# A change to a kernel

A Trainium2 kernel in Tile. Each change is traced through the code before it is run; then its result is given, and at the end why.

## The inputs

From the reference program:

~~~python
D_MODEL = 1024
BATCH = 1
SEQ = 512
DEPTH = 1
N_HEADS_A = 8
N_KV_HEADS_A = 2
HEAD_DIM_A = 64
IDX_HEADS = 8
IDX_DIM = 64
TOPK_MAX = 256
Q_BLOCK = 128
CONV_CH = 512
CONV_WIDTH = 31
N_MEM = 256
MEM_HEADS = 4
MEM_HEAD_DIM = 128
N_BRANCHES = 3
N_GROUPS = 4
EXPERTS_PER_GROUP = 8
N_EXPERTS = N_GROUPS * EXPERTS_PER_GROUP
TOP_K_INNER = 2
D_FF_EXPERT = 256
ROPE_THETA = 10000.0
EPS = 1e-6
SPLIT_SIZES = (
    N_HEADS_A * HEAD_DIM_A,
    N_KV_HEADS_A * HEAD_DIM_A,
    N_KV_HEADS_A * HEAD_DIM_A,
    IDX_HEADS * IDX_DIM,
    IDX_DIM,
    IDX_HEADS,
    2 * CONV_CH,
    MEM_HEADS * MEM_HEAD_DIM,
    N_BRANCHES * D_MODEL,
)
IN_COLS = sum(SPLIT_SIZES)
kernel_name = "hybrid_dsa_conformer_memory_hiermoe"
_drawn_inputs = setup_inputs
def setup_inputs(seed: int = 0) -> dict:
    key = jax.random.key(seed)
    ks = jax.random.split(key, 28)
    f32 = jnp.float32
    L = DEPTH
    def nrm(k, shape, fan_in):
        return jax.random.normal(k, shape, f32) * (fan_in ** -0.5)
    def gain(k, shape):
        return 1.0 + 0.05 * jax.random.normal(k, shape, f32)
    def small(k, shape, s):
        return s * jax.random.normal(k, shape, f32)
    return {
        "x": jax.random.normal(ks[0], (BATCH, SEQ, D_MODEL), f32),
        "mem": jax.random.normal(ks[1], (BATCH, N_MEM, D_MODEL), f32),
        "g_mix": gain(ks[2], (L, D_MODEL)),
        "w_in": nrm(ks[3], (L, D_MODEL, IN_COLS), D_MODEL),
        "b_gate": small(ks[4], (L, N_BRANCHES * D_MODEL), 0.02),
        "g_qa": gain(ks[5], (L, HEAD_DIM_A)),
        "g_ka": gain(ks[6], (L, HEAD_DIM_A)),
        "g_idx_k": gain(ks[7], (L, IDX_DIM)),
        "conv_w": nrm(ks[8], (L, CONV_WIDTH, 1, CONV_CH), CONV_WIDTH),
        "conv_b": small(ks[9], (L, CONV_CH), 0.02),
        "ln_g": gain(ks[10], (L, CONV_CH)),
        "ln_b": small(ks[11], (L, CONV_CH), 0.02),
        "g_mem": gain(ks[12], (L, D_MODEL)),
        "w_mem_kv": nrm(ks[13], (L, D_MODEL, 2 * MEM_HEADS * MEM_HEAD_DIM), D_MODEL),
        "g_qm": gain(ks[14], (L, MEM_HEAD_DIM)),
        "g_km": gain(ks[15], (L, MEM_HEAD_DIM)),
        "w_br_a": nrm(ks[16], (L, N_HEADS_A * HEAD_DIM_A, D_MODEL), N_HEADS_A * HEAD_DIM_A),
        "w_br_b": nrm(ks[17], (L, CONV_CH, D_MODEL), CONV_CH),
        "w_br_m": nrm(ks[18], (L, MEM_HEADS * MEM_HEAD_DIM, D_MODEL), MEM_HEADS * MEM_HEAD_DIM),
        "w_o": nrm(ks[19], (L, D_MODEL, D_MODEL), D_MODEL),
        "g_ffn": gain(ks[20], (L, D_MODEL)),
        "w_rg": nrm(ks[21], (L, D_MODEL, N_GROUPS), D_MODEL),
        "b_rg": small(ks[22], (L, N_GROUPS), 0.01),
        "w_re": nrm(ks[23], (L, D_MODEL, N_EXPERTS), D_MODEL),
        "b_re": small(ks[24], (L, N_EXPERTS), 0.01),
        "w_up": nrm(ks[25], (L, N_EXPERTS, D_MODEL, 2 * D_FF_EXPERT), D_MODEL),
        "w_down": nrm(ks[26], (L, N_EXPERTS, D_FF_EXPERT, D_MODEL), D_FF_EXPERT),
    }
def setup_inputs(seed=0):
    import zlib
    import numpy as np
    out = dict(_drawn_inputs(seed))
    spreads = {}
    factors = {'b_gate': 6.985,
     'g_qa': 3.334,
     'g_ka': 4.107,
     'ln_b': 11.698,
     'g_mem': 3.831,
     'g_qm': 5.763,
     'g_km': 5.743,
     'b_rg': 10.811,
     'b_re': 14.3,
     'conv_b': 6.149,
     'ln_g': 4.329,
     'g_ffn': 3.533}
    for name, (base, spread) in spreads.items():
        noise = np.random.default_rng([zlib.crc32(name.encode()), seed]).standard_normal(out[name].shape)
        drawn = base * np.exp(spread * noise) if base else spread * noise
        out[name] = __import__('jax').numpy.asarray(drawn.astype(out[name].dtype))
    for name, factor in factors.items():
        out[name] = (out[name] * factor).astype(out[name].dtype)
    return out
~~~

## The kernel

This version passes the check below. Parts that the changes do not touch are left out, as marked.

~~~python
from contextlib import ExitStack
import numpy as np
import concourse.bass as bass
import concourse.tile as tile
from concourse import mybir
F32 = mybir.dt.float32
F32R = mybir.dt.float32r
F16 = mybir.dt.float16
BF16 = mybir.dt.bfloat16
I32 = mybir.dt.int32
U32 = mybir.dt.uint32
AF = mybir.ActivationFunctionType
ALU = mybir.AluOpType
AX = mybir.AxisListType
PSUM = bass.MemoryType.PSUM
DRAM = bass.MemoryType.DRAM
P = 128
D = 1024
S = 512
NT = S // P
KD = D // P
NH = 8
HD = 64
CC = 512
CW = 31
NM = 256
MH = 4
NG = 4
EPG = 8
NE = 32
FF = 256
NW = NE // 2
CAP = 64
EPS = 1e-6
BIG = 1.0e30
GONE = -3.0e38
NPRE = 4
JX = 9
def pair(j):
    e = (j // EPG) * 2 * EPG + j % EPG
    return e, e + EPG
TURN = list(range(NPRE, NW)) + list(range(NPRE))
TURN.insert(TURN.index(JX) + 2, NW)
EARLY = [e for j in TURN[:NPRE] for e in pair(j)]
ENGS = (mybir.EngineType.Pool, mybir.EngineType.Activation, mybir.EngineType.PE,
        mybir.EngineType.DVE, mybir.EngineType.SP)
C_OFF = {}
_n = 0
for _name, _w in (("ones", P), ("iota", P), ("iota32", NE), ("far", 1), ("rows", 6), ("pri", NG), ("tok", NT), ("tie", NE), ("grp", NE), ("late", NE),
                  ("ident", P), ("tri", P), ("diag", P), ("cos", NT * 32), ("sin", NT * 32)):
    C_OFF[_name] = (_n, _n + _w)
    _n += _w
C_KEEP = C_OFF["ident"][0]
C_COLS = _n
S_OFF = {}
_n = 0
for _name, _w in (("g_mix", KD), ("g_mem", KD), ("b_gate", 24), ("conv_b", 4), ("ln_g", 4), ("ln_b", 4),
                  ("g_qm", 1), ("g_km", 1), ("conv_w", 4 * CW), ("g_qa", HD), ("g_k", 3 * HD),
                  ("g_ffn", KD), ("b_r", 36), ("w_r", KD * 36), ("pad", 1)):
    S_OFF[_name] = (_n, _n + _w)
    _n += _w
S_COLS = _n
W_KEYS = ([(n, c) for c in range(4) for n in ("cg", "ca", "qm")] + [(n, k) for n in ("kv", "wo") for k in range(KD)]
          + [("pj", b, c) for b in range(3) for c in range(4)] + [("gt", b, c) for b in range(3) for c in range(8)]
          + [("rkv", i) for i in range(3)] + [(n, i) for n in ("rqi", "rqa") for i in range(4)])
RING = 3
SPLIT = 3
NFREE = 3
NREST = 5
POOLED = 12 + NREST + 8
SLOTS = (["wn"] * NFREE + ["w3"] * 6 + ["w1"] * 6 + ["wx"] * NREST + ["ot"] * 4 + ["mg"] * 4
         + ["w"] * RING + ["wh", "wl", "xc", "wh", "wl", "wh", "wl"] + ["hw"] * 3 + ["hx"] * 2 + ["xc", "wg", "s5"])
AHEAD = 10
CONV_LOW = 1500
TOPK_LOW = 900
def build(nc, tc, I, O, dbg=None):
    V, A, G, T, SY = nc.vector, nc.scalar, nc.gpsimd, nc.tensor, nc.sync
    es = ExitStack()
    with es:
        cpool = es.enter_context(tc.tile_pool(name="cpool", bufs=1))
        wpool = es.enter_context(tc.tile_pool(name="wpool", bufs=RING))
        spool = es.enter_context(tc.tile_pool(name="spool", bufs=SPLIT))
        mpool = es.enter_context(tc.tile_pool(name="mpool", bufs=1))
        dpool = es.enter_context(tc.tile_pool(name="dpool", bufs=1, space=DRAM))
        h2d = dpool.tile([S, D], F32, name="h2d")
        def mark(label):
            if dbg and hasattr(dbg, "mark"):
                dbg.mark(label)
        xt0 = [mpool.tile([P, D], F32, name=f"x{t}", tag="mg", bufs=4) for t in range(NT)]
        p1a, p1b, pps = ExitStack(), ExitStack(), ExitStack()
        hp = es.enter_context(tc.tile_pool(name="hp", bufs=1, side="right"))
        bp = p1b.enter_context(tc.tile_pool(name="bp", bufs=1, side="right"))
        gp = p1a.enter_context(tc.tile_pool(name="gp", bufs=1))
        cst = cpool.tile([P, C_KEEP], F32, name="cst")
        csg = gp.tile([P, C_COLS - C_KEEP], F32, name="csg")
        sm = gp.tile([P, S_COLS], F32, name="sm")
        A.dma_start(sm[:, 0:2 * KD], I["sm"][:, 0:2 * KD])
        C = {k: cst[:, a:b] if b <= C_KEEP else csg[:, a - C_KEEP:b - C_KEEP] for k, (a, b) in C_OFF.items()}
        Q = {k: sm[:, a:b] for k, (a, b) in S_OFF.items()}
        ident = C["ident"]
        identr = cpool.tile([P, P], F32R, name="identr")
        tri16 = cpool.tile([P, 2 * P], BF16, name="tri16")
        nhalf = cpool.tile([P, 16], F32, name="nhalf")
        G.memset(nhalf, -0.5)
        def small(name, n, dt=F32, tag="small", bufs=16):
            return cpool.tile([P, n], dt, name=name, tag=tag, bufs=bufs)
        def split_into(wh, wl, w):
            A.copy(wh, w)
            V.tensor_sub(wl, w, wh.bitcast(F32))
        def raw_w(*key):
            w = wpool.tile([P, 1024], F32, name="w", tag="w")
            SY.dma_start(w, I["wp"][W_KEYS.index(key)])
            return w
        def split_w(w, n=1024):
            wh = spool.tile([P, 1024], F32R, name="wh", tag="wh")
            wl = spool.tile([P, 1024], F32R, name="wl", tag="wl")
            split_into(wh[:, :n], wl[:, :n], w[:, :n])
            return wh, wl
        def next_w(*key, n=1024):
            return split_w(raw_w(*key), n)
        def rsqrt(out, src, mul, add):
            V.tensor_scalar(out, src, mul, add, op0=ALU.mult, op1=ALU.add)
            G.tensor_tensor(out, out, nhalf[:, :out.shape[1]], op=ALU.pow)
        def evac_split(hi, lo, ps, scale=None):
            if scale is None:
                A.copy(hi, ps)
                V.tensor_sub(lo, ps, hi.bitcast(F32))
            else:
                A.activation(hi, ps, AF.Copy, scale=scale)
                V.scalar_tensor_tensor(lo, ps, scale, hi.bitcast(F32), op0=ALU.mult, op1=ALU.subtract)
        def mm3(ps, ah, al, bh, bl, first, last):
            T.matmul(ps, ah, bh, start=first, stop=False)
            T.matmul(ps, ah, bl, start=False, stop=False)
            T.matmul(ps, al, bh, start=False, stop=last)
        pp = pps.enter_context(tc.tile_pool(name="pp", bufs=1, space=PSUM))
        def mmt(name="mm"):
            return pp.tile([P, 512], F32, name=name, tag="mm", bufs=3)
        def pvt(name="pv"):
            return pp.tile([P, 512], F32, name=name, tag="pv", bufs=1)
        def sct(name="sc"):
            return pp.tile([P, 512], F32, name=name, tag="sc", bufs=2)
        def trt(dt=F32):
            return pp.tile([P, 512], dt, name="tr", tag="tr", bufs=2)
        BUFS = dict(A=8, B=8, gt=8, y=4, pt=5, ph=2, pl=2, ms=4)
        def g2(tag, name, dt=F32, shape=(P, 512)):
            pool = bp if tag in ("A", "B") else gp
            return pool.tile(list(shape), dt, name=name, tag=tag, bufs=BUFS[tag])
        def h_pairs(name):
            hi, lo = [], []
            for k in range(KD):
                if k >= 3:
                    x2 = hp.tile([P, 1024], F32R, name=f"{name}{k}", tag="hw" if k < 6 else "hx", bufs=3 if k < 6 else 2)
                    hi.append(x2[:, 0:512])
                    lo.append(x2[:, 512:1024])
                    continue
                tags = ("xh", "xl") if k < 2 else ("th", "ah")
                hi.append(hp.tile([P, 512], F32R, name=f"{name}h{k}", tag=tags[0], bufs=2 if k < 2 else 1))
                lo.append(hp.tile([P, 512], F32R, name=f"{name}l{k}", tag=tags[1], bufs=2 if k < 2 else 1))
            return hi, lo
        def ot_pair(name):
            return [[hp.tile([P, 2, S], F32R, name=f"{name}{v}{i}", tag="ot", bufs=4) for i in range(2)] for v in "hl"]
        conv_w = gp.tile([P, 4 * CW], F32, name="conv_wh")
        bgate = cpool.tile([P, 24], F32, name="bgate")
        gcol = cpool.tile([P, KD], F32, name="gcol")
        lng = gp.tile([P, 8], F32, name="lng")
        gqk = gp.tile([P, 1], F32, name="gqk")
        b_r = cpool.tile([P, 36], F32, name="b_r")
        gwr = cpool.tile([P, KD * 36], F32, name="gwr")
        def rope_tables(g, name):
            t = gp.tile([P, NT, 4, 32], F32, name=name)
            cos = C["cos"].rearrange("p (t d) -> p t d", t=NT)
            sin = C["sin"].rearrange("p (t d) -> p t d", t=NT)
            g1 = g[:, None, 0:32].to_broadcast([P, NT, 32])
            g2_ = g[:, None, 32:64].to_broadcast([P, NT, 32])
            V.tensor_mul(t[:, :, 0, :], cos, g1)
            V.tensor_mul(t[:, :, 1, :], sin, g2_)
            V.tensor_mul(t[:, :, 2, :], cos, g2_)
            V.tensor_mul(t[:, :, 3, :], sin, g1)
            return t
        def sum_sq(ss, xt, on_act, tag="ms"):
            junk = g2(tag, "junk", BF16, (P, D))
            if on_act:
                A.activation(junk, xt, AF.Square, accum_out=ss)
            else:
                V.tensor_tensor_reduce(junk, xt, xt, scale=1.0, scalar=0.0, op0=ALU.mult, op1=ALU.add, accum_out=ss)
        mark("mem kv")
        kv_raw = [raw_w("kv", 0)]
        mx = [hp.tile([P, D], F32, name=f"m{i}", tag=("hx", "hw")[i // 2], bufs=2 + i // 2) for i in range(4)]
# ... lines 189 to 200 left out
        def transpose_x():
            for k in range(KD):
                ps = (trt if k % 2 == 0 else sct)()
                for t in range(NT):
                    T.transpose(ps[:, t * P:(t + 1) * P], xn[2 * t + k // 4][:, (k % 4) * P:(k % 4 + 1) * P], ident)
                evac_split(hh[k], hl[k], ps, Q["g_mix"][:, k:k + 1])
        kvp = [[mmt("kv00"), mmt("kv01")], [mmt("kv10"), pvt("kv11")]]
        xn, rm = [], []
        for k in range(KD):
# ... lines 210 to 224 left out
            for m in range(2):
                o = (k % 2) * 256 + m * P
                ah, al = mh[k // 2][:, o:o + P], ml[k // 2][:, o:o + P]
                for n in range(2):
                    mm3(kvp[m][n], ah, al, wh[:, n * 512:(n + 1) * 512], wl[:, n * 512:(n + 1) * 512],
                        k == 0, k == KD - 1)
        SY.dma_start(sm[:, 2 * KD:], I["sm"][:, 2 * KD:])
# ... lines 232 to 261 left out
        def cm_unit(ps, wh, wl, rh=None, rl=None, parts=1):
            rh, rl = rh or hh, rl or hl
            n = len(rh)
            for i in range(parts):
                for a, b in ((wh, rh), (wl, rh), (wh, rl)):
                    for k in range(i * n // parts, (i + 1) * n // parts):
                        T.matmul(ps, a[:, k * P:(k + 1) * P], b[k], start=(a is wh and b is rh and k == 0),
                                 stop=(b is rl and k == n - 1))
        mark("conv")
        U = [gp.tile([P, CW - 1 + S], F32, name=f"u{c}", tag="u", bufs=4) for c in range(4)]
        Y = [None] * 4
        def conv_tap(c, j):
            w = conv_w[:, c * CW + j:c * CW + j + 1]
            if j == 0:
                Y[c] = g2("y", f"y{c}")
                V.tensor_scalar(Y[c], U[c][:, 0:S], w, Q["conv_b"][:, c:c + 1], op0=ALU.mult, op1=ALU.add)
            else:
                V.scalar_tensor_tensor(Y[c], U[c][:, j:j + S], w, Y[c], op0=ALU.mult, op1=ALU.add)
        for c in range(4):
            ps = mmt()
            cm_unit(ps, *next_w("cg", c))
            if c == 0:
                V.tensor_scalar_mul(conv_w, Q["conv_w"], 0.5)
            th = g2("gt", "th")
            A.activation(th, ps, AF.Tanh, scale=0.5)
# ... lines 287 to 298 left out
        V.tensor_copy(tri16[:, P:2 * P], C["ones"])
# ... lines 300 to 307 left out
        QM, PM = {}, {}
# ... lines 309 to 348 left out
        def mem_s2(h):
            pts = PM.pop(h)
            pv = pvt("pvm")
            for b in range(2):
                ps = trt()
                for t in range(NT):
                    o = (t % 2) * 256 + b * P
                    T.transpose(ps[:, t * P:(t + 1) * P], pts[t // 2][:, o:o + P], ident)
                ph, pl = g2("ph", "pmh", F32R), g2("pl", "pml", F32R)
                evac_split(ph, pl, ps)
                mm3(pv, vmh[b][:, h * P:(h + 1) * P], vml[b][:, h * P:(h + 1) * P], ph, pl, b == 0, b == 1)
            evac_split(omh[h // 2][:, h % 2, :], oml[h // 2][:, h % 2, :], pv)
        def gate_unit(b, c):
            ps = mmt("gate")
            cm_unit(ps, *next_w("gt", b, c))
            t = g2("gt", "gt")
            A.activation(t, ps, AF.Tanh, scale=0.5, bias=bgate[:, b * 8 + c:b * 8 + c + 1])
            return t
        MG = [None] * 4
        def merged(c):
            if MG[c // 2] is None:
                MG[c // 2] = mpool.tile([P, 1024], F32, name=f"mg{c // 2}", tag="mg", bufs=4)
            return MG[c // 2][:, (c % 2) * 512:(c % 2 + 1) * 512]
# ... lines 372 to 405 left out
        for i in range(NFREE):
            w = cpool.tile([P, 1024], F32, name="we", tag="wn", bufs=NFREE)
# ... lines 408 to 448 left out
        wix = gp.tile([P, 32], F32, name="wix")
# ... lines 450 to 502 left out
        QI = {}
# ... lines 504 to 509 left out
        def idx_scores(t):
            n = (t + 1) * P
            sc = gp.tile([P, CW - 1 + S], F32, name=f"score{t}", tag="u", bufs=4)[:, 0:n]
# ... lines 513 to 524 left out
            V.tensor_add(sc[:, t * P:n], sc[:, t * P:n], C["diag"])
# ... lines 526 to 528 left out
        def topk(t):
            with tc.high_priority(offset=-TOPK_LOW):
                for r in range(16):
                    v8 = small(f"v8{t}", 8, tag="v8", bufs=4)
                    V.max(v8, sel[t])
                    V.match_replace(sel[t], v8, sel[t], GONE)
                V.tensor_scalar(sel[t], sel[t], GONE * 0.5, -BIG, op0=ALU.is_gt, op1=ALU.mult)
# ... lines 536 to 541 left out
        rsa = gp.tile([P, 32], F32, name="rsa")
        raws = tm_group(512, 2, range(NT), "rqa")
        QA = {}
# ... lines 545 to 586 left out
        PA = {}
# ... lines 588 to 654 left out
        ea = es.enter_context(tc.tile_pool(name="ea", bufs=1, reuse_waits="tile"))
        rp = es.enter_context(tc.tile_pool(name="rp", bufs=1, side="right", reuse_waits="tile"))
        at_pos = {}
        def expert_at(e):
            return nc.values_load(ordi[0:1, e:e + 1], engines=(mybir.EngineType.SP,), min_val=0, max_val=NE - 1,
                                  skip_runtime_bounds_check_because="an index of 32 values")
        def chunk(e, c):
            if e in EARLY:
                return I["we"][e, c]
            if e not in at_pos:
                at_pos[e] = expert_at(e)
            return I["we"][bass.ds(at_pos[e], 1), c].rearrange("o p n -> (o p) n")
# ... lines 667 to 677 left out
        slots = SLOTS
        bufs = {tag: slots.count(tag) for tag in slots}
        fetched = list(first_we)
        def fetch(count, behind=None):
            for n in range(len(fetched), min(len(fetched) + count, len(seq))):
                tag = slots[n % len(slots)]
                w = pools[tag].tile([P, 1024], F32, name="we", tag=tag, bufs=bufs[tag])
                if behind is not None and tag in ("ot", "mg", "s5"):
                    G.tensor_copy(w[:, 0:1], behind[:, 0:1])
                e, c = seq[n]
                (G if n < NFREE + POOLED else SY).dma_start(w, chunk(e, c))
                fetched.append(w)
        def expert_raw(e, c):
            n = seq.index((e, c))
            if len(fetched) <= n:
                fetch(n + 1 - len(fetched))
            w, fetched[n] = fetched[n], None
            return w
        def eat(tag, name, bufs=1, dt=F32):
            return ea.tile([P, 1024], dt, name=name, tag=tag, bufs=bufs)
        x_v = I["xt"].rearrange("k p n -> p k n")
        X = []
        for c in range(KD // 2):
            xt = rp.tile([P, 2, S], F32, name=f"xr{c}", tag="xc", bufs=2)
# ... lines 702 to 709 left out
        held = {"s4b": eat("s4b", "x1c")}
# ... lines 711 to 716 left out
        def back(c, xs):
            ps = trt()
            for t in range(NT):
                T.transpose(ps[:, t * P:(t + 1) * P], xs[:, t * P:(t + 1) * P], ident)
            ys = ys2[:, (c % 2) * 512:(c % 2 + 1) * 512]
            if c < KD - 2:
                A.activation(xs[:, 512:1024], ps, AF.Square)
                V.reduce_sum(sqs[:, :, c], xs[:, 512:1024].rearrange("p (t d) -> p t d", t=NT), axis=AX.X)
            A.copy(ys, ps)
            y3 = ys.rearrange("p (t d) -> p t d", t=NT)
            (SY if c >= KD - 2 else A).dma_start(h2d_v[:, :, c * P:(c + 1) * P], y3)
            A.dma_start(out_v[:, :, c * P:(c + 1) * P], y3)
        sqs = ea.tile([P, NT, KD], F32, name="sqs")
        XS = [None] * KD
        def logits(c):
            xs = XS[c]
            for t in range(NT):
                T.matmul(lg[:, t * 36:(t + 1) * 36], xs[:, t * P:(t + 1) * P], gwr[:, c * 36:(c + 1) * 36],
                         start=False, stop=False)
            for t in range(NT):
                if c >= KD - 2:
                    T.matmul(lg[:, 144 + t:145 + t], xs[:, 512 + t * P:512 + (t + 1) * P], C["ones"][:, 0:1],
                             start=False, stop=(c == KD - 1 and t == NT - 1))
            return xs
# ... lines 741 to 757 left out
        def busy_pe(n, x, w=ident):
            junk = mmt("junk")
            for _ in range(n):
                T.matmul(junk, w, x, start=True, stop=True)
# ... lines 762 to 765 left out
        def r3(name, *dims, at=None, dt=F32):
            n = int(np.prod(dims))
            if at is None:
                at = taken[0]
                taken[0] += n
            assert at + n <= 1024
            t_ = scr[:, at:at + n]
            if dt is not F32:
                t_ = t_.bitcast(dt)
            ax = " ".join(f"a{i}" for i in range(len(dims)))
            return t_, t_.rearrange(f"p ({ax}) -> p {ax}", **{f"a{i}": d_ for i, d_ in enumerate(dims)})
# ... lines 777 to 779 left out
        _, L = r3("lgs", NT, 36)
# ... lines 781 to 788 left out
        V.scalar_tensor_tensor(pr, d4, 0.0, C["pri"][:, None, :].to_broadcast([P, NT, NG]), op0=ALU.is_equal, op1=ALU.mult)
# ... lines 790 to 801 left out
        V.tensor_tensor(oh, C["iota32"][:, None, None, :].to_broadcast([P, NT, 2, NE]),
                        i8[:, :, 0:2, None].to_broadcast([P, NT, 2, NE]), op=ALU.is_equal)
        WS = ea.tile([P, NT * NE], BF16, name="wsum")
        V.tensor_add(WS.rearrange("p (t e) -> p t e", t=NT), oh[:, :, 0, :], oh[:, :, 1, :])
        R = sct("rank")
        T.matmul(R[:, 0:NT * NE], tri16[:, 0:P], WS, start=True, stop=False)
        for u in range(1, NT):
            T.matmul(R[:, u * NE:NT * NE], tri16[:, P:2 * P], WS[:, 0:(NT - u) * NE], start=False, stop=(u == NT - 1))
        V16 = ea.tile([P, 2 * NT, NE], F16, name="slot_tok")
        V.tensor_mul(V16.rearrange("p (t k) e -> p t k e", t=NT), oh,
                     C["tok"][:, :, None, None].to_broadcast([P, NT, 2, NE]))
        SLOT = cpool.tile([P, 2 * NT], F32, name="slot")
        rk_at = taken[0]
# ... lines 815 to 818 left out
        def one_hot(rt, sl):
            V.tensor_tensor(rt[:, 0:2 * NT * CAP].rearrange("p (i s) -> p i s", s=CAP),
                            C["iota"][:, None, 0:CAP].to_broadcast([P, 2 * NT, CAP]),
                            sl[:, :, None].to_broadcast([P, 2 * NT, CAP]), op=ALU.is_equal)
        def list_mm(ps, rt, val):
            for i in range(2 * NT):
                for h in range(2):
                    T.matmul(ps[h * CAP:(h + 1) * CAP], rt[:, i * CAP:(i + 1) * CAP], val(i, h),
                             start=(i == 0), stop=(i == 2 * NT - 1))
        V16v = V16.rearrange("p n (q h i) -> p n h q i", q=2, h=2)
        def token_lists(ps, rt):
            list_mm(ps[:, 0:NW].rearrange("p (q i) -> p q i", q=2), rt, lambda i, h: V16v[:, i, h])
        def slot_tokens(ps, pool, tag, n=NW):
            idx = pool.tile([P, n], I32, name=tag + "idx")
            V.tensor_scalar_add(idx, ps[:, 0:n], float(S))
            return idx
        def slot_scales(ps, pool, tag, n=NW):
            hr = pool.tile([P, n], F32, name=tag + "hr")
            V.tensor_copy(hr, ps[:, 0:n])
            wt = pool.tile([P, n], F32, name=tag + "wt")
            V.tensor_mul(wt, ps[:, n:2 * n], hr)
            return hr, wt
        RB = ea.tile([P, 512], F16, name="soh16", tag="soh16", bufs=1)
        one_hot(RB, SLOT)
        token_lists(lists, RB)
        first = slot_tokens(lists, ea, "f")
        zero = small("zero", 1)
        V.tensor_scalar(zero, first[:, 0:1], 0.0, None, op0=ALU.mult)
        SLOTL = cpool.tile([P, 2 * NT], F32, name="slotl")
        V.tensor_scalar_add(SLOTL, SLOT, zero)
        i8f2 = cpool.tile([P, NT, 2], F32, name="picks")
# ... lines 850 to 853 left out
        key = small("key", NE, tag="key", bufs=4)
        V.scalar_tensor_tensor(key, cn[:, 0:NE], zero, C["tie"], op0=ALU.add, op1=ALU.add)
        e4f, e4 = r3("e4", NT, NG)
        A.activation(e4, d4, AF.Exp, bias=zero)
        dv, ex, se = small("dv", NT), small("ex", NT), small("se", NT)
# ... lines 859 to 861 left out
        w2 = cpool.tile([P, NT, 2], F32, name="w2")
# ... lines 863 to 868 left out
        eq = es.enter_context(tc.tile_pool(name="eq", bufs=1, space=PSUM, reuse_waits="tile"))
        def ht(tag, name, dt=F32):
            return hp.tile([P, 512], dt, name=name, tag=tag, bufs=2 if tag in ("xh", "xl") else 1)
# ... lines 872 to 874 left out
        def gather(j, ix, col=None):
            col = j if col is None else col
            G.indirect_dma_start(out=xg[j % len(xg)].bitcast(F32), out_offset=None, in_=h2d,
                                 in_offset=bass.IndirectOffsetOnAxis(ap=ix[:, col:col + 1], axis=0),
                                 bounds_check=S - 1, oob_is_err=False)
        XT = {}
        def order_experts():
            k8 = small("k8", 8)
            V.max(k8, key)
            most2, busyf = cpool.tile([P, 16], U32, name="most2"), small("busyf", 2)
            V.max_index(most2[:, 0:8], k8, key)
            V.tensor_copy(busyf[:, 0:1], most2[:, 0:1])
            g2x, gk = small("g2x", 2), small("gk", NE, tag="key", bufs=4)
            V.scalar_tensor_tensor(gk, C["iota32"], busyf[:, 0:1], C["grp"], op0=ALU.is_equal, op1=ALU.mult)
            V.reduce_max(g2x[:, 0:1], gk, axis=AX.X)
            other, k8b = small("other", NE, tag="key", bufs=4), small("k8b", 8)
            V.tensor_scalar(other, C["grp"], g2x[:, 0:1], -1024.0, op0=ALU.is_equal, op1=ALU.mult)
            V.tensor_add(other, other, key)
            V.max(k8b, other)
            V.max_index(most2[:, 8:16], k8b, other)
            V.tensor_copy(busyf[:, 1:2], most2[:, 8:9])
            V.scalar_tensor_tensor(gk, C["iota32"], busyf[:, 1:2], C["grp"], op0=ALU.is_equal, op1=ALU.mult)
            V.reduce_max(g2x[:, 1:2], gk, axis=AX.X)
            turn, dx = small("turn", 2), small("dx", 1)
# ... lines 899 to 904 left out
            ok, dd = cpool.tile([P, 2], F32, name="stays"), small("dd", 2)
            lk = small("lk", 2 * NE, tag="lk", bufs=1)
            V.tensor_copy(ORD, C["iota32"])
            for h in range(2):
                V.scalar_tensor_tensor(lk[:, h * NE:(h + 1) * NE], C["iota32"], H2[:, h:h + 1], C["late"], op0=ALU.is_equal, op1=ALU.mult)
            V.reduce_max(ok, lk.rearrange("p (h e) -> p h e", h=2), axis=AX.X)
            for h in range(2):
# ... lines 912 to 917 left out
            V.tensor_copy(ordi, ORD)
            xr, far = small("xr", 12), small("far", 2)
            V.tensor_scalar(far, ok, C["far"], None, op0=ALU.mult)
            V.scalar_tensor_tensor(far, H2, 6.0 * P, far, op0=ALU.mult, op1=ALU.add)
            for h in range(2):
                V.tensor_scalar(xr[:, 6 * h:6 * h + 6], C["rows"], far[:, h:h + 1], None, op0=ALU.add)
            V.tensor_copy(xrow, xr)
        H2 = cpool.tile([P, 2], F32, name="h2x")
        ORD = cpool.tile([P, NE], F32, name="order")
        ordi = cpool.tile([P, NE], I32, name="ordi")
        xrow = cpool.tile([P, 12], I32, name="xrow")
        VT = ea.tile([P, 2 * NT, 2, NE], F32, name="slot_val")
        VTv = VT.rearrange("p n a (q h i) -> p n h a q i", q=2, h=2)
        def scale_lists(ps, rt):
            list_mm(ps[:, 0:2 * NW].rearrange("p (a q i) -> p a q i", a=2, q=2), rt, lambda i, h: VTv[:, i, h])
        def place():
            oht = hp.tile([P, 512], F32, name="oht", tag="ah", bufs=1)
            oh = oht[:, 0:2 * NT * NE].rearrange("p (t k e) -> p t k e", t=NT, k=2)
            V.tensor_tensor(oh, ORD[:, None, None, :].to_broadcast([P, NT, 2, NE]),
                            i8f2[:, :, :, None].to_broadcast([P, NT, 2, NE]), op=ALU.is_equal)
            V.tensor_add(WS.rearrange("p (t e) -> p t e", t=NT), oh[:, :, 0, :], oh[:, :, 1, :])
            V.tensor_mul(V16.rearrange("p (t k) e -> p t k e", t=NT), oh,
                         C["tok"][:, :, None, None].to_broadcast([P, NT, 2, NE]))
            lists = eq.tile([P, 512], F32, name="lists2", tag="dn", bufs=2)
            token_lists(lists, RB)
            midx = slot_tokens(lists, cpool, "m")
            v4 = VT.rearrange("p (t k) a e -> p t k a e", t=NT)
            V.tensor_mul(v4[:, :, :, 0, :], oh, rs[:, :, None, None].to_broadcast([P, NT, 2, NE]))
            V.tensor_mul(v4[:, :, :, 1, :], oh, w2[:, :, :, None].to_broadcast([P, NT, 2, NE]))
            RT = eat("s4b", "soh")
            one_hot(RT, SLOTL)
            scales = eq.tile([P, 512], F32, name="scales", tag="dn", bufs=2)
            scale_lists(scales, RT)
            return (midx,) + slot_scales(scales, cpool, "m")
        mxi = cpool.tile([P, NW + 1], I32, name="mxi")
        SLOT2 = cpool.tile([P, 2 * NT], F32, name="slot2")
        def further():
            mkf = small("mk", 4 * NT, tag="mk", bufs=1)
            mk = mkf.rearrange("p (t k h) -> p t k h", t=NT, k=2)
            V.tensor_tensor(mk, i8f2[:, :, :, None].to_broadcast([P, NT, 2, 2]),
                            H2[:, None, None, :].to_broadcast([P, NT, 2, 2]), op=ALU.is_equal)
            m3 = mk.rearrange("p t k h -> p (t k) h")
            off, beyond = small("off", 2 * NT), small("beyond", 2 * NT)
            V.tensor_add(off, m3[:, :, 0], m3[:, :, 1])
            V.scalar_tensor_tensor(SLOT2, off, -float(CAP), SLOT, op0=ALU.mult, op1=ALU.add)
            V.tensor_scalar_add(beyond, SLOT, -float(CAP))
            X16 = cpool.tile([P, 2 * NT, 2], F16, name="xtok")
            V.tensor_mul(X16.rearrange("p (t k) h -> p t k h", t=NT), mk,
                         C["tok"][:, :, None, None].to_broadcast([P, NT, 2, 2]))
            XV = cpool.tile([P, 2 * NT, 2, 2], F32, name="xval")
            xv = XV.rearrange("p (t k) h a -> p t k h a", t=NT)
            V.tensor_mul(xv[:, :, :, :, 0], mk, rs[:, :, None, None].to_broadcast([P, NT, 2, 2]))
            V.tensor_mul(xv[:, :, :, :, 1], mk, w2[:, :, :, None].to_broadcast([P, NT, 2, 2]))
            XB = ea.tile([P, 512], F16, name="soh16x", tag="soh16", bufs=1)
            one_hot(XB, beyond)
            extra = eq.tile([P, FF], F32, name="extra", tag="at", bufs=2)
            list_mm(extra[:, 0:1], XB, lambda i, h: X16[:, i, h:h + 1])
            xl = (slot_tokens(extra, cpool, "x", 1),)
            XR = eat("s4b", "sohx")
            one_hot(XR, beyond)
            extra = eq.tile([P, FF], F32, name="extra2", tag="at", bufs=2)
            list_mm(extra[:, 0:2], XR, lambda i, h: XV[:, i, h, :])
            xl += slot_scales(extra, cpool, "x", 1)
            cn = eq.tile([P, FF], F32, name="count2", tag="at", bufs=2)
            for t in range(NT):
                T.matmul(cn[:, 0:NE], tri16[:, P:2 * P], WS[:, t * NE:(t + 1) * NE], start=(t == 0), stop=(t == NT - 1))
            left = small("left", NE, tag="key", bufs=4)
            V.tensor_scalar(left, ORD, H2[:, 0:1], None, op0=ALU.is_equal)
            V.scalar_tensor_tensor(left, ORD, H2[:, 1:2], left, op0=ALU.is_equal, op1=ALU.add)
            V.scalar_tensor_tensor(left, left, -float(CAP), cn[:, 0:NE], op0=ALU.mult, op1=ALU.add)
            mxc = small("mxc", 1)
            V.reduce_max(mxc, left, axis=AX.X)
            V.tensor_copy(mxi[:, 0:1], mxc)
            mxp = small("mxp", NW)
            V.reduce_max(mxp.rearrange("p (q i) -> p q i", q=2), left.rearrange("p (q h i) -> p q i h", q=2, h=2), axis=AX.X)
            V.tensor_copy(mxi[:, 1:], mxp)
            return xl
        def window_x(j, hold=None):
            xt = [ht("xh", "xt"), ht("xl", "xt")]
            for i in range(2):
                ps = eq.tile([P, 512], F32R, name="xtr", tag="tr", bufs=2)
# ... lines 999 to 1003 left out
                        A.activation(xt[i][:, k * P:(k + 1) * P], ps[:, k * P:(k + 1) * P].bitcast(F32), AF.Copy,
                                     scale=gcol[:, 4 * i + k:4 * i + k + 1])
                else:
                    V.tensor_tensor(xt[i].rearrange("p (k n) -> p k n", k=4), ps.bitcast(F32).rearrange("p (k n) -> p k n", k=4),
                                    gcol[:, 0:4, None].to_broadcast([P, 4, P]), op=ALU.mult)
            return xt
        acts = ht("th", "acts")
        def activate(ps, lst, j, col=None):
            col = j if col is None else col
            hr, wt = lst[1][:, col:col + 1], lst[2][:, col:col + 1]
            ac = acts[:, (j % 2) * FF:(j % 2 + 1) * FF]
            A.activation(ac, ps[:, 0:FF], AF.Silu, scale=hr)
            V.scalar_tensor_tensor(ac, ps[:, FF:2 * FF], wt, ac, op0=ALU.mult, op1=ALU.mult)
            return ac
        def scatter(j, yp, ix, col=None):
            col = j if col is None else col
            y = eat("s4b", "y")
            A.copy(y[:, 0:512], yp[0])
            V.tensor_copy(y[:, 512:1024], yp[1])
            G.indirect_dma_start(out=O["out"], out_offset=bass.IndirectOffsetOnAxis(ap=ix[:, col:col + 1], axis=0),
                                 in_=y, in_offset=None, bounds_check=S - 1, oob_is_err=False, compute_op=ALU.add)
        def up(xt, c, ws, ps):
            for i in range(2):
                k = 2 * c + i
                o = (k % 4) * P
                for h in range(2):
                    T.matmul(ps[h * CAP:(h + 1) * CAP], xt[k // 4][:, o + h * CAP:o + (h + 1) * CAP],
                             ws[h][:, i * 512:(i + 1) * 512], start=(k == 0), stop=(k == KD - 1))
        def act_t(ac, j):
            pt = eq.tile([P, FF], F32, name="atr", tag="at", bufs=2)
            for f in range(2):
                T.transpose(pt[:, f * P:(f + 1) * P], ac[:, f * P:(f + 1) * P], ident)
            at = acth[:, (j % 2) * FF:(j % 2 + 1) * FF]
            V.tensor_copy(at, pt)
            return at
        def down(at, f, ws, yp):
            for n in range(2):
                for h in range(2):
                    T.matmul(yp[n][h * CAP:(h + 1) * CAP], at[:, f * P + h * CAP:f * P + (h + 1) * CAP],
                             ws[h][:, n * 512:(n + 1) * 512], start=(f == 0), stop=(f == 1))
        def lists_of(b):
            j = TURN[b]
            return (xlist, 0) if j == NW else (mlist, j)
        def fill(b):
            if b <= NW:
                lst, col = ((first,), TURN[b]) if b < NPRE else lists_of(b)
                gather(b, lst[0], col)
        we_rows = I["we"].rearrange("e c p n -> (e c p) n")
        def again(c):
            for h in range(2):
                G.indirect_dma_start(out=kept[c][h], out_offset=None, in_=we_rows,
                                     in_offset=bass.IndirectOffsetOnAxis(ap=xrow[:, 6 * h + c:6 * h + c + 1], axis=0),
                                     bounds_check=NE * 6 * P - 1, oob_is_err=False)
        kept = {}
        def weights(b, c):
            j = TURN[b]
            if j == NW:
                return kept[c]
            ws = [expert_raw(e, c) for e in pair(j)]
            if j == JX:
                kept[c] = ws
            return ws
        def down_all(b):
            yp = [eq.tile([P, 512], F32, name=f"dn{n}", tag="dn", bufs=2) for n in range(2)]
            for f in range(2):
                down(AT[b], f, weights(b, 4 + f), yp)
            if TURN[b] == JX:
                for f in range(2):
                    again(4 + f)
            lst, col = lists_of(b)
            scatter(b, yp, lst[0], col)
        def value(i):
            return nc.values_load(mxi[0:1, i:i + 1], min_val=0, max_val=S,
                                  skip_runtime_bounds_check_because="a count of at most 512 tokens")
        AC, AT = {}, {}
# ... lines 1079 to 1083 left out
        fill(2)
        for b in range(NW + 1):
            ps = eq.tile([P, 512], F32, name="up", tag="up", bufs=2)
            for c in range(4):
                if b == 0 and c == 2:
                    mlist = place()
                    acth = ht("ah", "acth")
                if b == 1 and c == 1:
                    xlist = further()
                if b == NPRE and c == 0:
                    most = value(0)
                if c == 2:
                    if b >= 1:
# ... lines 1097 to 1111 left out
        def extra_windows(j, sl):
            ids = [expert_at(e) for e in pair(j)]
            with tc.For_i(0, S // CAP - 1, 1):
                V.tensor_scalar_add(sl, sl, -float(CAP))
                ps = eq.tile([P, 512], F32, name="lists2", tag="tr", bufs=2)
                rb = eat("wg", "soh16o").bitcast(F16)
                one_hot(rb, sl)
                token_lists(ps, rb)
                idx = slot_tokens(ps, ea, "o")
                ro = eat("wg", "soh2")
                ps = eq.tile([P, 512], F32, name="scales2", tag="tr", bufs=2)
                one_hot(ro, sl)
                scale_lists(ps, ro)
                lst = (idx,) + slot_scales(ps, ea, "o")
                gather(j, lst[0])
                xt = window_x(j)
                ps = eq.tile([P, 512], F32, name="up", tag="up", bufs=2)
                def chunks(c):
                    ws = []
                    for e in ids:
                        w = rp.tile([P, 1024], F32, name="w3", tag="w3", bufs=6)
                        SY.dma_start(w, I["we"][bass.ds(e, 1), c].rearrange("o p n -> (o p) n"))
                        ws.append(w)
                    return ws
# ... lines 1136 to 1138 left out
                yp = [eq.tile([P, 512], F32, name=f"dn{n}", tag="dn", bufs=2) for n in range(2)]
                for f in range(2):
                    down(at, f, chunks(4 + f), yp)
                scatter(j, yp, lst[0])
        with tc.If(most > CAP):
            for j in range(NW):
                cj = value(1 + j)
                with tc.If(cj > CAP):
                    sl = small("sl", 2 * NT, tag="sl", bufs=1)
                    V.tensor_copy(sl, SLOT2)
                    extra_windows(j, sl)
def layout(x, mem, g_mix, w_in, b_gate, g_qa, g_ka, g_idx_k, conv_w, conv_b, ln_g, ln_b, g_mem, w_mem_kv,
           g_qm, g_km, w_br_a, w_br_b, w_br_m, w_o, g_ffn, w_rg, b_rg, w_re, b_re, w_up, w_down):
    f = lambda a: np.ascontiguousarray(np.asarray(a))
    w_in = f(w_in)[0]
    wk = w_in.reshape(KD, P, -1).transpose(1, 0, 2)
    def cm(cols):
        return wk[:, :, cols].reshape(P, 1024)
    ch = {}
    wkv = f(w_mem_kv)[0].reshape(KD, P, 1024)
    wo = f(w_o)[0].reshape(KD, P, 1024).transpose(1, 0, 2)
    for c in range(4):
        ch["cg", c] = cm(slice(1864 + c * P, 1864 + (c + 1) * P))
        ch["ca", c] = cm(slice(1352 + c * P, 1352 + (c + 1) * P))
        ch["qm", c] = cm(slice(2376 + c * P, 2376 + (c + 1) * P))
    for k in range(KD):
        ch["kv", k] = wkv[k]
        ch["wo", k] = wo[:, :, k * P:(k + 1) * P].reshape(P, 1024)
    for b, w in enumerate((w_br_a, w_br_b, w_br_m)):
        w = f(w)[0].reshape(4, P, 4, 2, P).transpose(2, 1, 3, 0, 4)
        for c in range(4):
            ch["pj", b, c] = w[c].reshape(P, 1024)
        for c in range(8):
            ch["gt", b, c] = cm(slice(2888 + b * 1024 + c * P, 2888 + b * 1024 + (c + 1) * P))
    def tm(name, idx, per):
        w = np.concatenate([wk[:, :, a:b] for a, b in idx], axis=2)
        for i, k in enumerate(range(0, KD, per)):
            c = w[:, k:k + per].reshape(P, -1)
            if c.shape[1] < 1024:
                c = np.concatenate([c, np.zeros((P, 1024 - c.shape[1]), np.float32)], axis=1)
            ch[name, i] = c
    tm("rkv", [(512, 640), (1280, 1344), (640, 768), (1344, 1352)], 3)
    tm("rqi", [(768, 1280)], 2)
    tm("rqa", [(0, 512)], 2)
    wp = np.stack([ch[k] for k in W_KEYS])
    up = f(w_up)[0].reshape(NE, 4, 2, P, 512).transpose(0, 1, 3, 2, 4).reshape(NE, 4, P, 1024)
    dn = f(w_down)[0].reshape(NE, 2, P, 1024)
    we = np.ascontiguousarray(np.concatenate([up, dn], axis=1))
    def col(a, n):
        return f(a)[0].reshape(n, P).T
    def row(a):
        a = f(a)[0]
        return np.broadcast_to(a, (P, a.shape[0]))
    cw = f(conv_w)[0][:, 0, :].reshape(CW, 4, P).transpose(2, 1, 0).reshape(P, 4 * CW)
    wr = np.concatenate([f(w_rg)[0], f(w_re)[0]], axis=1).reshape(KD, P, 36).transpose(1, 0, 2).reshape(P, -1)
    parts = dict(g_mix=col(g_mix, KD), g_mem=col(g_mem, KD), b_gate=col(b_gate, 24), conv_b=col(conv_b, 4),
                 ln_g=col(ln_g, 4), ln_b=col(ln_b, 4), g_qm=col(g_qm, 1), g_km=col(g_km, 1), conv_w=cw,
                 g_qa=row(g_qa), g_k=np.concatenate([row(g_ka), row(g_ka), row(g_idx_k)], axis=1),
                 g_ffn=col(g_ffn, KD), b_r=np.concatenate([row(b_rg), row(b_re)], axis=1), w_r=wr, pad=np.zeros((P, 1), np.float32))
    sm = np.ascontiguousarray(np.concatenate([parts[k] for k in S_OFF], axis=1).astype(np.float32))
    x, mem = f(x)[0], f(mem)[0]
    return dict(x=x.reshape(NT, P, D), xt=np.ascontiguousarray(x.T).reshape(KD, P, S), mem=mem.reshape(2, P, D),
                memt=np.ascontiguousarray(mem.T.reshape(2, 4, P, 256).transpose(0, 2, 1, 3)).reshape(2, P, D), wp=wp, we=we, sm=sm,
                cst=constants())
def constants():
    p = np.arange(P)
    inv = (10000.0 ** (-np.arange(32) / 32.0)).astype(np.float32)
    ang = (np.arange(S, dtype=np.float32)[:, None] * inv[None, :]).astype(np.float32)
    parts = dict(
        ident=np.eye(P), tri=(p[:, None] < p[None, :]), ones=np.ones((P, P)),
        iota=np.broadcast_to(p[None, :], (P, P)), diag=np.where(p[None, :] <= p[:, None], 0.0, -BIG),
        cos=np.cos(ang.astype(np.float64)).reshape(NT, P, 32).transpose(1, 0, 2).reshape(P, -1),
        sin=np.sin(ang.astype(np.float64)).reshape(NT, P, 32).transpose(1, 0, 2).reshape(P, -1),
        iota32=np.broadcast_to(np.arange(NE)[None, :], (P, NE)),
        pri=np.broadcast_to(np.array([8.0, 4, 2, 1])[None, :], (P, NG)),
        tok=np.arange(NT)[None, :] * P + p[:, None] - S,
        tie=np.broadcast_to((NE - 1 - np.arange(NE))[None, :] / 64.0, (P, NE)),
        grp=np.broadcast_to((np.arange(NE) // EPG)[None, :], (P, NE)),
        late=np.broadcast_to(np.array([e not in EARLY for e in range(NE)])[None, :], (P, NE)),
        far=np.where(p == 0, 0.0, 65536.0)[:, None], rows=np.arange(6)[None, :] * P + p[:, None])
    return np.ascontiguousarray(np.concatenate([np.asarray(parts[k], np.float32) for k in C_OFF], axis=1))
def kernel(**inputs):
    import concourse.bacc as bacc
    from concourse.bass_utils import run_bass_kernel_spmd
    arrays = {f"in_{k}": v for k, v in layout(**inputs).items()}
    nc = bacc.Bacc("TRN2", target_bir_lowering=False, num_devices=1, dynamic_dma_scratch_size=4096)
    I = {k[3:]: nc.dram_tensor(k, v.shape, mybir.dt.from_np(v.dtype), kind="ExternalInput").ap()
         for k, v in arrays.items()}
    O = {"out": nc.dram_tensor("out", (S, D), F32, kind="ExternalOutput").ap()}
    with tile.TileContext(nc) as tc:
        build(nc, tc, I, O)
    r = run_bass_kernel_spmd(nc, [arrays], core_ids=[0])
    return r.results[0]["out"].reshape(1, S, D)
~~~

## The check

Each version is built for the chip and then run in the instruction-level simulator with its race detector on. The run must end, and the outputs must be finite and agree with the reference within bounds. A version can fail by a data race, a semaphore race, a deadlock, NaN or inf, wrong values, a read of memory that it has not written, or a refusal by the build. The simulator fills memory that was never written with NaN and refuses most reads of bytes that still belong to an earlier tile. Tile gives a tile its slot at its first write; tiles of one tag take their slots in the order in which the code first writes them, while other ready work may be reordered; a deadlock over slots is found when the kernel is built.

## Change 1, to the kernel above

~~~diff
--- before.py
+++ after.py
@@ -46,7 +46,7 @@
         mybir.EngineType.DVE, mybir.EngineType.SP)
 C_OFF = {}
 _n = 0
-for _name, _w in (("ones", P), ("iota", P), ("iota32", NE), ("far", 1), ("rows", 6), ("pri", NG), ("tok", NT), ("tie", NE), ("grp", NE), ("late", NE),
+for _name, _w in (("ones", P), ("iota", CAP), ("iota32", NE), ("far", 1), ("rows", 6), ("pri", NG), ("tok", NT), ("tie", NE), ("grp", NE), ("late", NE),
                   ("ident", P), ("tri", P), ("diag", P), ("cos", NT * 32), ("sin", NT * 32)):
     C_OFF[_name] = (_n, _n + _w)
     _n += _w
@@ -65,7 +65,7 @@
           + [("rkv", i) for i in range(3)] + [(n, i) for n in ("rqi", "rqa") for i in range(4)])
 RING = 3
 SPLIT = 3
-NFREE = 3
+NFREE = 4
 NREST = 5
 POOLED = 12 + NREST + 8
 SLOTS = (["wn"] * NFREE + ["w3"] * 6 + ["w1"] * 6 + ["wx"] * NREST + ["ot"] * 4 + ["mg"] * 4
@@ -159,7 +159,7 @@
             return hi, lo
         def ot_pair(name):
             return [[hp.tile([P, 2, S], F32R, name=f"{name}{v}{i}", tag="ot", bufs=4) for i in range(2)] for v in "hl"]
-        conv_w = gp.tile([P, 4 * CW], F32, name="conv_wh")
+        conv_w = Q["conv_w"]
         bgate = cpool.tile([P, 24], F32, name="bgate")
         gcol = cpool.tile([P, KD], F32, name="gcol")
         lng = gp.tile([P, 8], F32, name="lng")
@@ -926,7 +926,7 @@
         ORD = cpool.tile([P, NE], F32, name="order")
         ordi = cpool.tile([P, NE], I32, name="ordi")
         xrow = cpool.tile([P, 12], I32, name="xrow")
-        VT = ea.tile([P, 2 * NT, 2, NE], F32, name="slot_val")
+        VT = ht("th", "slot_val").rearrange("p (n a e) -> p n a e", n=2 * NT, a=2)
         VTv = VT.rearrange("p n a (q h i) -> p n h a q i", q=2, h=2)
         def scale_lists(ps, rt):
             list_mm(ps[:, 0:2 * NW].rearrange("p (a q i) -> p a q i", a=2, q=2), rt, lambda i, h: VTv[:, i, h])
@@ -1007,7 +1007,6 @@
                     V.tensor_tensor(xt[i].rearrange("p (k n) -> p k n", k=4), ps.bitcast(F32).rearrange("p (k n) -> p k n", k=4),
                                     gcol[:, 0:4, None].to_broadcast([P, 4, P]), op=ALU.mult)
             return xt
-        acts = ht("th", "acts")
         def activate(ps, lst, j, col=None):
             col = j if col is None else col
             hr, wt = lst[1][:, col:col + 1], lst[2][:, col:col + 1]
@@ -1087,7 +1086,7 @@
             for c in range(4):
                 if b == 0 and c == 2:
                     mlist = place()
-                    acth = ht("ah", "acth")
+                    acts, acth = ht("th", "acts"), ht("ah", "acth")
                 if b == 1 and c == 1:
                     xlist = further()
                 if b == NPRE and c == 0:
@@ -1206,7 +1205,7 @@
     ang = (np.arange(S, dtype=np.float32)[:, None] * inv[None, :]).astype(np.float32)
     parts = dict(
         ident=np.eye(P), tri=(p[:, None] < p[None, :]), ones=np.ones((P, P)),
-        iota=np.broadcast_to(p[None, :], (P, P)), diag=np.where(p[None, :] <= p[:, None], 0.0, -BIG),
+        iota=np.broadcast_to(p[None, :CAP], (P, CAP)), diag=np.where(p[None, :] <= p[:, None], 0.0, -BIG),
         cos=np.cos(ang.astype(np.float64)).reshape(NT, P, 32).transpose(1, 0, 2).reshape(P, -1),
         sin=np.sin(ang.astype(np.float64)).reshape(NT, P, 32).transpose(1, 0, 2).reshape(P, -1),
         iota32=np.broadcast_to(np.arange(NE)[None, :], (P, NE)),
@@ -1221,7 +1220,7 @@
     import concourse.bacc as bacc
     from concourse.bass_utils import run_bass_kernel_spmd
     arrays = {f"in_{k}": v for k, v in layout(**inputs).items()}
-    nc = bacc.Bacc("TRN2", target_bir_lowering=False, num_devices=1, dynamic_dma_scratch_size=4096)
+    nc = bacc.Bacc("TRN2", target_bir_lowering=False, num_devices=1, dynamic_dma_scratch_size=2048)
     I = {k[3:]: nc.dram_tensor(k, v.shape, mybir.dt.from_np(v.dtype), kind="ExternalInput").ap()
          for k, v in arrays.items()}
     O = {"out": nc.dram_tensor("out", (S, D), F32, kind="ExternalOutput").ap()}
~~~

### Trace

1. The hunks, in the diff's order.
 - `C_OFF`: "iota" goes from 128 to 64 columns, so `C_KEEP`, `cst` and every later offset move by 64.
 - `NFREE` 3 to 4: tag "wn" in `cpool`, the length of `SLOTS`, and the Pool/SP split in `fetch`.
 - `conv_w` becomes `Q["conv_w"]`, a view of `sm`. The separate `gp` tile goes.
 - `VT` leaves `ea` and becomes an `hp` tile of tag "th", `bufs` 1, viewed as `[P, 8, 2, 32]`.
 - `acts = ht("th", "acts")` moves from before `activate` to after `place()` at `b == 0 and c == 2`.
 - `constants()`: iota is built 64 wide.
 - `dynamic_dma_scratch_size` 4096 to 2048.

2. Iota. Does a printed reader take columns past 63? `one_hot` takes `C["iota"][:, None, 0:CAP]`, and CAP is 64. The array has `p[None, :CAP]` broadcast to `(P, CAP)`, which is 64 columns, matching the width in `C_OFF`. Host concatenation follows the order of `C_OFF`, so later names land where their views point. `csg` is `C_COLS - C_KEEP` wide, and both terms fall by 64. Closed for the printed readers. The load of `cst` is left out.

3. `NFREE`. `SLOTS` was 3+6+6+5+4+4+3+7+3+2+3 = 46 entries and is now 47. Pool's range in `fetch` is `n < NFREE + POOLED`, with POOLED = 12+5+8 = 25, so n = 4..28. Those are w3 (4..9), w1 (10..15), wx (16..20), ot (21..24) and mg (25..28). Before, the same tags were at 3..27, so the split between queues still falls at the first "w". `fetched` starts from `first_we`; the loop `for i in range(NFREE)` creates four tiles with `bufs=NFREE`. The lines that load them are left out.

4. Is the kept window (JX = 9) hurt by the longer ring? `TURN` is 4,5,6,7,8,9,10,16,11,..., so JX is b = 5 and NW is b = 7. If `seq` follows `TURN` at 12 chunks a window, JX takes n = 60..71, and the same ring entries return at n = 107..118, used at b = 9 or later when NW's reads at b = 7 are past. Before, they returned at 106..117. One more chunk of distance loosens the ring. Where `fetch` is called in the window loop is left out.

5. `conv_w`. The scale is `V.tensor_scalar_mul(conv_w, Q["conv_w"], 0.5)` under `if c == 0`. Output and input are now the same bytes, 124 fp32 columns. Could the 2-port mode spoil an in-place run? The Trainium skill, on VectorE's perf modes, gives the hazard for a partial overlap, where port 1 overwrites elements that port 0 has yet to read. Here shift is 0, so each element is read before its own write and by the same port. The scale runs once. The bytes come from `SY.dma_start(sm[:, 2 * KD:], ...)`, since conv_w starts at column 8+8+24+4+4+4+1+1 = 54, past 16. `conv_tap` wants the halved values under the name `conv_w` and gets them. No printed line wants the unhalved ones. Closed.

6. Space. In the later phase: +4096 (wn), -256 (iota), -2048 (VT: 8*2*32*4), -2048 (scratch) = -256 bytes. In the `gp` phase: +4096 - 256 - 512 (496 padded to a multiple of 32) - 2048 = +1280 bytes. The total of the pools cannot be formed from the printed lines, so this stays a small open risk.

7. Scratch. Pool issues the fetches at n = 4..28, the gathers and the scatters. A 128-row transfer puts 9 descriptors of 16 bytes on each engine and side, per the Trainium skill's page on DMA. That is 144 bytes, so if the setting is the ring's bytes per partition, several transfers fit in 2048. How the builder treats a full ring is not stated. This is a weak risk only.

8. `VT`, shape and name. `ht` is defined just after `eq`, ahead of `VT`. Tag "th" is 512 fp32 and VT needs 8*2*32 = 512, so the rearrange fits. `VTv` splits e into q, h, i = 2, 2, 8, wait-free of any pool detail; 2*2*8 = 32 holds. The PE reads and DVE writes are on SBUF fp32 as before.

9. `VT`, lifetime in the window loop. The first write is in `place()`: `V.tensor_mul(v4[:, :, :, 0, :], oh, ...)` and its twin for `w2`. The first read is `scale_lists(scales, RT)`, still in `place()`. Then `acts, acth = ht("th", "acts"), ht("ah", "acth")` names a second tile of "th". The tag has one slot: `bufs=2 if tag in ("xh", "xl") else 1`. The first write of `acts` is `A.activation(ac, ps[:, 0:FF], AF.Silu, scale=hr)` in `activate`, needed for the first window. It must wait until `VT` is released. If `scale_lists` in `place()` were VT's last reader, this would close.

10. Is there another reader? `scale_lists` reads `VTv[:, i, h]`. `further()` uses its own `XV`, not VT. `extra_windows` has the printed line `scale_lists(ps, ro)`, so it reads VT for every overfull window. It is called under `with tc.If(most > CAP)`, after the whole window loop. The branch is a run-time one: the Python body is traced at every build, whatever the counts are.

11. What follows for the slot. VT's release depends on all its accessors, the matmuls in the last `If` included. `acts` needs that slot at its first write, in the window loop. The chain is: `activate` of window 0 waits for VT's release; the release waits for `scale_lists` in `extra_windows`; that block stands after the window loop, is scheduled as one unit, and cannot be mixed with instructions outside it. Its last counts also need `mxi` and `SLOT2`, but those do not free the slot.

12. Could the scheduler lift the `If` ahead of window 0's `activate`? The `If` is a separate block placed after the loop, and its scatter accumulates into `O["out"]` beside the loop's scatters. The order does not turn round, so the slot never comes free. Before the change VT had its own tag in `ea`, and `acts` had "th" to itself in the window loop, so both could live to the end. The neighbouring pair on "ah" differs: `oht` is read only inside `place()`, so `acth` gets its slot.

13. Weighing. Iota and the in-place scale close on printed lines, and the ring closes if `seq` follows `TURN`. The `gp` growth of 1280 bytes and the smaller scratch are possible refusals without a printed line behind them. The shared "th" slot is a cycle on every schedule: `acts` waits for a tile whose last reader comes after every use of `acts` in the loop. Run-time routing does not matter. The forecast is a deadlock over slots, found when the kernel is built.

Verdict before the run: it deadlocks (chance of passing: 4 in 100).

### Result

The version deadlocked.

~~~text
DeadlockException: Deadlock detected!
Tile acts_5015 (needed by I-5045, InstActivation from kernel.py::1014) is waiting for a slot of tag 'th' of pool 'hp' (bufs=1); all of that tag's slots are held by slot_val_4859.
Tile up_5177 (needed by I-5178, InstMatmult from kernel.py::1029) is waiting for a slot of tag 'up' (without tag= or offset=, a tile's tag is its name) of pool 'eq' (bufs=2); all of that tag's slots are held by up_4958, up_5047.
Tile xt_5249 (needed by I-5256, InstTensorTensor from kernel.py::1007) is waiting for a slot of tag 'xh' of pool 'hp' (bufs=2); all of that tag's slots are held by xt_5131, xt_5190.
Tile xt_5250 (needed by I-5262, InstActivation from kernel.py::1004) is waiting for a slot of tag 'xl' of pool 'hp' (bufs=2); all of that tag's slots are held by xt_5132, xt_5191.
Tile xtr_5333 (needed by I-5334, InstMatmult from kernel.py::1001) is waiting for a slot of tag 'tr' of pool 'eq' (bufs=2); all of that tag's slots are held by xtr_5251, xtr_5257.
Tile we_5434 (needed by I-5435, InstDMACopy from kernel.py::688) is waiting for a slot of tag 'w1' of pool 'ea' (bufs=6); all of that tag's slots are held by we_4303, we_4305, we_5391, we_5400, we_5402, we_5432.
If the tiles on a line above must be live at the same time, raise bufs= for their tag or give some of them another tag.
  line 1227, in kernel: with tile.TileContext(nc) as tc:
~~~

## Trying a fix

Steps 9 to 11 found it: `acts_5015`, needed by I-5045, waits for the one slot of "th", held by `slot_val_4859`; the five other waits likely queue behind it. Overfull windows need their own copy of the values, rebuilt in tag "xc", so `VT` ends inside `place()`.

~~~diff
--- before.py
+++ after.py
@@ -927,13 +927,20 @@
         ordi = cpool.tile([P, NE], I32, name="ordi")
         xrow = cpool.tile([P, 12], I32, name="xrow")
-        VT = ht("th", "slot_val").rearrange("p (n a e) -> p n a e", n=2 * NT, a=2)
-        VTv = VT.rearrange("p n a (q h i) -> p n h a q i", q=2, h=2)
-        def scale_lists(ps, rt):
-            list_mm(ps[:, 0:2 * NW].rearrange("p (a q i) -> p a q i", a=2, q=2), rt, lambda i, h: VTv[:, i, h])
+        rkeep = ea.tile([P, NT], F32, name="rkeep")
+        def picked(oh):
+            V.tensor_tensor(oh, ORD[:, None, None, :].to_broadcast([P, NT, 2, NE]),
+                            i8f2[:, :, :, None].to_broadcast([P, NT, 2, NE]), op=ALU.is_equal)
+        def slot_vals(flat, oh):
+            vt = flat.rearrange("p (n a e) -> p n a e", n=2 * NT, a=2)
+            v4 = vt.rearrange("p (t k) a e -> p t k a e", t=NT)
+            V.tensor_mul(v4[:, :, :, 0, :], oh, rkeep[:, :, None, None].to_broadcast([P, NT, 2, NE]))
+            V.tensor_mul(v4[:, :, :, 1, :], oh, w2[:, :, :, None].to_broadcast([P, NT, 2, NE]))
+            return vt.rearrange("p n a (q h i) -> p n h a q i", q=2, h=2)
+        def scale_lists(ps, rt, vtv):
+            list_mm(ps[:, 0:2 * NW].rearrange("p (a q i) -> p a q i", a=2, q=2), rt, lambda i, h: vtv[:, i, h])
         def place():
             oht = hp.tile([P, 512], F32, name="oht", tag="ah", bufs=1)
             oh = oht[:, 0:2 * NT * NE].rearrange("p (t k e) -> p t k e", t=NT, k=2)
-            V.tensor_tensor(oh, ORD[:, None, None, :].to_broadcast([P, NT, 2, NE]),
-                            i8f2[:, :, :, None].to_broadcast([P, NT, 2, NE]), op=ALU.is_equal)
+            picked(oh)
             V.tensor_add(WS.rearrange("p (t e) -> p t e", t=NT), oh[:, :, 0, :], oh[:, :, 1, :])
             V.tensor_mul(V16.rearrange("p (t k) e -> p t k e", t=NT), oh,
@@ -942,11 +949,10 @@
             token_lists(lists, RB)
             midx = slot_tokens(lists, cpool, "m")
-            v4 = VT.rearrange("p (t k) a e -> p t k a e", t=NT)
-            V.tensor_mul(v4[:, :, :, 0, :], oh, rs[:, :, None, None].to_broadcast([P, NT, 2, NE]))
-            V.tensor_mul(v4[:, :, :, 1, :], oh, w2[:, :, :, None].to_broadcast([P, NT, 2, NE]))
+            V.tensor_copy(rkeep, rs)
+            vtv = slot_vals(ht("th", "slot_val"), oh)
             RT = eat("s4b", "soh")
             one_hot(RT, SLOTL)
             scales = eq.tile([P, 512], F32, name="scales", tag="dn", bufs=2)
-            scale_lists(scales, RT)
+            scale_lists(scales, RT, vtv)
             return (midx,) + slot_scales(scales, cpool, "m")
         mxi = cpool.tile([P, NW + 1], I32, name="mxi")
@@ -1110,4 +1116,8 @@
         mark("overflow")
         def extra_windows(j, sl):
+            vx = rp.tile([P, 1024], F32, name="vx", tag="xc", bufs=2)
+            oh = vx[:, 512:768].rearrange("p (t k e) -> p t k e", t=NT, k=2)
+            picked(oh)
+            vtv = slot_vals(vx[:, 0:512], oh)
             ids = [expert_at(e) for e in pair(j)]
             with tc.For_i(0, S // CAP - 1, 1):
@@ -1121,5 +1131,5 @@
                 ps = eq.tile([P, 512], F32, name="scales2", tag="tr", bufs=2)
                 one_hot(ro, sl)
-                scale_lists(ps, ro)
+                scale_lists(ps, ro, vtv)
                 lst = (idx,) + slot_scales(ps, ea, "o")
                 gather(j, lst[0])
~~~

`VT` now has its last reader in `place()`, so `acts` gets "th". Each overfull window rebuilds 512 values plus 256 for `oh` in a 1024-wide "xc" tile, whose ring users end with the window loop. `rkeep` adds only four fp32 to `ea` and spares a left-out buffer behind `rs` a longer life. The risks are the space total, the halved scratch, and the new writes inside the conditional block. A pass is more likely than not. Chance of passing: 73 in 100.

The patched version passed the check.

The run confirms that the patch cures the fault and that the pools fit with `NFREE = 4` and the 2048-byte scratch; the patched version was not run on a chip. No printed line shows whether a count passed `CAP` in the check, so the pass alone does not show that the rebuilt values were used at run time; by the code, `slot_vals` writes all 512 by the same formula in both places. The rebuild stands before `tc.For_i`, so it is made once per call of `extra_windows` and not once per pass of that loop. That "xc" serves the ring from `rp`, and what lies behind `rs`, were guesses at left-out lines. `VT`'s 2048-byte saving stays; the overfull branch gains the rebuild.

## Why change 1 failed

The deciding rule is Tile's: a tile takes its slot at its first write, and the slot comes free only when every accessor is done, those inside a later conditional block included. The build's message shows the holder. Before the change `VT` had a tag of its own in `ea`, and `acts` had "th" to itself in the window loop, so both could live to the end.

On a chip. The build stops while the instructions are being ordered, so no program exists and nothing reaches a chip.

The trace in hindsight. Steps 9 to 11 decided it, and they hold. Step 4 rests on `seq`, whose lines are left out, and step 12 on how the `If` block is placed, which the message bears out. Step 6 counts the scratch setting as bytes a partition, which no printed line settles. The failing build's message reports neither doubt of steps 6 and 7, over space with `NFREE = 4` and over the 2048-byte scratch; the patched version keeps both settings, adds four fp32 a partition in `ea`, and passed.

To carry over. When a tile is moved onto a one-slot tag shared with another tile, look for every access to the first, reads and writes, including those in conditional blocks traced later, before taking its slot as free for the second.
